# A change to a kernel

A Trainium2 kernel in Tile. Each change is traced through the code before it is run; then its result is given, and at the end why.

## The inputs

From the reference program:

~~~python
D_MODEL = 1024
BATCH = 1
SEQ = 2048
DEPTH = 2
N_EVEN = (DEPTH + 1) // 2
N_ODD = DEPTH // 2
DN_ALPHA = (2.0 * DEPTH) ** 0.25
DN_BETA = (8.0 * DEPTH) ** -0.25
RNN_WIDTH = D_MODEL // 2
RNN_HEADS = 8
RNN_HEAD_DIM = RNN_WIDTH // RNN_HEADS
CONV_WIDTH = 4
RG_C = 8.0
MLA_HEADS = 8
MLA_NOPE = 64
MLA_ROPE = 32
MLA_V = 64
MLA_Q_RANK = D_MODEL // 4
MLA_KV_RANK = D_MODEL // 8
MLA_WIDTH = MLA_HEADS * MLA_V
ROPE_THETA = 10000.0
Q_BLOCK = 128
AB_WIDTH = RNN_WIDTH + MLA_WIDTH
AB_IN = RNN_WIDTH + AB_WIDTH + MLA_Q_RANK + MLA_KV_RANK + MLA_ROPE
SSD_INNER = 2 * D_MODEL
SSD_HEAD_DIM = 64
SSD_HEADS = SSD_INNER // SSD_HEAD_DIM
SSD_GROUPS = 4
SSD_STATE = 128
SSD_CHUNK = 128
SSD_CONV_DIM = SSD_INNER + 2 * SSD_GROUPS * SSD_STATE
SSD_IN = SSD_INNER + SSD_CONV_DIM + SSD_HEADS
kernel_name = "hybrid_rglru_mla_ssd_deepnorm"
~~~

The reference program's inputs, by name, type and shape:

~~~text
x: float32 [1, 2048, 1024]
positions: int32 [1, 2048]
ab_w_in: float32 [1, 1024, 1952]
ab_conv_w: float32 [1, 4, 512]
ab_conv_b: float32 [1, 512]
ab_gate_a_w: float32 [1, 8, 64, 64]
ab_gate_a_b: float32 [1, 512]
ab_gate_x_w: float32 [1, 8, 64, 64]
ab_gate_x_b: float32 [1, 512]
ab_lambda: float32 [1, 512]
mla_q_norm: float32 [1, 256]
mla_kv_norm: float32 [1, 128]
mla_w_uq: float32 [1, 256, 768]
mla_w_ukv: float32 [1, 128, 1024]
ab_w_out: float32 [1, 1024, 1024]
ab_ln_g: float32 [1, 1024]
ab_ln_b: float32 [1, 1024]
ssd_w_in: float32 [1, 1024, 5152]
ssd_conv_w: float32 [1, 4, 3072]
ssd_conv_b: float32 [1, 3072]
ssd_dt_bias: float32 [1, 32]
ssd_a_log: float32 [1, 32]
ssd_d: float32 [1, 32]
ssd_norm: float32 [1, 2048]
ssd_w_out: float32 [1, 2048, 1024]
ssd_ln_g: float32 [1, 1024]
ssd_ln_b: float32 [1, 1024]
~~~

## The kernel

This version passes the check below. Parts that the changes do not touch are left out, as marked.

~~~python
import math
from contextlib import ExitStack
import concourse.bass as bass
import concourse.tile as tile
from concourse import mybir
F32 = mybir.dt.float32
F32R = mybir.dt.float32r
I32 = mybir.dt.int32
AF = mybir.ActivationFunctionType
ALU = mybir.AluOpType
AX = mybir.AxisListType
P = 128
SEQ = 2048
DM = 1024
CH = 512
NCH = SEQ // CH
KB = DM // P
NT = SEQ // P
ALPHA = (2.0 * 2) ** 0.25
NEG = -2.0 ** 100
SCALE = 96 ** -0.5
C_ID, C_TRI, C_ONE = 0, 128, 256
C_FREQ, C_PH, C_TURN = 384, 416, 448
NCST = 480
V_CW, V_CB, V_BA, V_BX, V_LAM, V_QN, V_KN = 0, 16, 20, 24, 28, 32, 34
NV0 = 35
GROUPS = [(pr, c, e) for pr in range(4) for c in ((3, 1, 0, 2) if pr == 3 else (3, 2, 1, 0)) for e in range(2)]
EL, TL, LAG, SLACK = 3, 1, 5, 4
GL, GT, RT = 3, 3, 5
DONE, AT, ST, LA = 3, 1, 2, 2
VB = 2
SP, F1, F2 = 4, 6, 3
VISITS = ([(t, (0,)) for t in range(F1 + F2)] + [(t, (1,)) for t in range(F1 + F2)]
          + [(t, (0, 1)) for t in range(F1 + F2, NT)])
XS = (2, 3, 6, 7, 8, 9, 4, 5, 0, 1)
class K:
    def __init__(self, tc, A, out, dbg=None):
        self.tc, self.nc, self.A, self.out, self.dbg = tc, tc.nc, A, out, dbg or {}
        self.defer = []
        self.unit = 0
    def later(self, lag, fn):
        self.defer.append((self.unit + lag, fn))
    def tick(self):
        self.unit += 1
        while True:
            due = [d for d in self.defer if d[0] <= self.unit]
            if not due:
                return
            d = due[0]
            self.defer.remove(d)
            d[1]()
    def flush(self):
        while self.defer:
            self.tick()
    def flush_of(self, *names):
        while True:
            due = sorted((d for d in self.defer if any(n in d[1].__qualname__ for n in names)), key=lambda d: d[0])
            if not due:
                return
            self.defer.remove(due[0])
            due[0][1]()
    def load_at(self, at, slot, src, lag=3, eng=None, rows=None):
        nc, box = self.nc, []
        eng = eng or (nc.vector, nc.gpsimd)
        def read():
            st = self.stp.tile([P, 1024], F32, tag="st", name="st")
            nc.sync.dma_start(out=st, in_=src)
            box.append(st)
        def split():
            dst = self.W[:, slot] if isinstance(slot, int) else slot
            hi, lo = dst[:, 0:1024], dst[:, 1024:2048]
            if rows is not None:
                for k in range(2):
                    h, w = slice(512 * k, 512 * k + 512), rows[:, k:k + 1]
                    nc.scalar.activation(out=hi[:, h], in_=box[0][:, h], func=AF.Copy, scale=w)
                    nc.vector.scalar_tensor_tensor(out=lo[:, h], in0=box[0][:, h], scalar=w, in1=hi[:, h].bitcast(F32),
                                                   op0=ALU.mult, op1=ALU.subtract)
                return
            if eng[0] is nc.vector:
                nc.scalar.copy(hi, box[0])
            else:
                nc.gpsimd.tensor_scalar(out=hi, in0=box[0], scalar1=1.0, scalar2=0.0, op0=ALU.mult, op1=ALU.add)
            for k in range(2):
                h = slice(512 * k, 512 * k + 512)
                self.lo(eng[k], lo[:, h], box[0][:, h], hi[:, h])
        self.later(at + lag, split)
        if at:
            self.later(at, read)
        else:
            read()
    def psum(self):
        return self.pp.tile([P, 512], F32, tag="ps", name="ps")
    def lo(self, eng, out, src, hi):
        eng.tensor_tensor(out=out, in0=src, in1=hi.bitcast(F32), op=ALU.subtract)
    def mm3(self, ps, terms):
        n = len(terms)
        for i, ((ah, al), (bh, bl)) in enumerate(terms):
            if i and i % 4 == 0:
                self.tick()
            self.nc.tensor.matmul(ps, ah, bh, start=(i == 0), stop=False)
            self.nc.tensor.matmul(ps, ah, bl, start=False, stop=False)
            self.nc.tensor.matmul(ps, al, bh, start=False, stop=(i == n - 1))
    def load_w(self, slot, src):
        nc = self.nc
        st = self.stp.tile([P, 1024], F32, tag="st", name="st")
        nc.sync.dma_start(out=st, in_=src)
        hi, lo = self.W[:, slot, 0:1024], self.W[:, slot, 1024:2048]
        nc.scalar.copy(hi, st)
        self.lo(nc.gpsimd, lo, st, hi)
    def ktile(self, idx):
# ... lines 111 to 113 left out
    def run(self):
        nc, tc, A = self.nc, self.tc, self.A
        with ExitStack() as ctx:
# ... lines 117 to 137 left out
            D["li"] = dp.tile([len(GROUPS), 512], F32, name="d_li")
# ... lines 139 to 181 left out
    def layer0(self):
# ... lines 183 to 205 left out
        with ExitStack() as c2:
            self.at = c2.enter_context(tc.tile_pool(name="at", bufs=1))
            self.prp = lambda: c2.enter_context(tc.tile_pool(name="pr", bufs=2))
# ... lines 209 to 362 left out
    def load_wc(self, s, at=1):
# ... lines 364 to 374 left out
        self.later(at + 2, split)
        self.later(at, read)
# ... lines 377 to 495 left out
    def qkv_begin(self):
# ... lines 497 to 513 left out
        def kunit(pr, c):
            ps = self.psum()
            self.mm3(ps, [((self.wkv[:, 0, pr * 128:pr * 128 + 128], self.wkv[:, 1, pr * 128:pr * 128 + 128]),
                           (cT[c][:, 0, 2], cT[c][:, 1, 2]))])
            def post():
# ... lines 519 to 521 left out
                nc.sync.dma_start(out=self.D["k"][pr, c].bitcast(F32), in_=hl.bitcast(F32))
            self.later(1, post)
        for kb in range(2):
# ... lines 525 to 534 left out
    def phase_qkv(self):
# ... lines 536 to 559 left out
        for n, (pr, c, e) in enumerate(GROUPS):
            if n < 8:
                self.attn_kv(n)
            qunit(2 * pr + e, c)
# ... lines 564 to 571 left out
    def load_k(self, pr, kc, e):
        r = slice(64 * e, 64 * e + 64)
        self.nc.sync.dma_start(out=self.ring[r, 4 * e + kc, :].bitcast(F32),
                               in_=self.D["k"][pr, kc, r].bitcast(F32).rearrange("p s n -> p (s n)"))
# ... lines 576 to 581 left out
    def load_q(self, n):
        pr, c, e = GROUPS[n]
        self.qst[n] = self.stp.tile([P, 512], F32, tag="st", name="st")
        self.nc.sync.dma_start(out=self.qst[n], in_=self.D["q"][2 * pr + e, c])
# ... lines 586 to 589 left out
    def phase_attn(self):
        nc, A, p, v = self.nc, self.A, self.at, self.nc.vector
        vv = self.W[:, 0:8, :].rearrange("p h (k n) -> p h k n", n=128)
        ring, D = self.ring, self.D
        N = len(GROUPS)
        im = self.im
        ptx = p.tile([P, 2, 1024], F32R, name="ptx")
        g, li, y = (p.tile([P, 512], F32, name=k) for k in ("g", "li", "y"))
        half = lambda e: slice(64 * e, 64 * e + 64)
        mx = [p.tile([P, 12], F32, name=f"mx{i}") for i in range(6)]
        sms = [p.tile([P, 8], F32, name=f"ls{i}") for i in range(4)]
        prp = self.prp()
        prob, sums, accs = {}, {}, {}
        ready, flow = [], []
        end = [lambda: None, lambda: None]
        def scores(n, i):
            pr, c, e = GROUPS[n]
            q = ring[:, 8 + n % 2, :]
            qh, ql = q[:, i * 128:i * 128 + 128], q[:, 512 + i * 128:512 + i * 128 + 128]
            m, banks = mx[(4 * n + i) % 6], {}
            nm = m[:, 4:5] if c else m[:, 0:1]
            if i == 0:
                sums[n] = sms[n % 4]
            ls = sums[n]
            def bank(kc):
                nw = 512 if kc < c else 128 * (i + 1)
                ps = self.psum()
                k = ring[:, 4 * e + kc, :]
                nc.tensor.matmul(ps[:, 0:nw], qh, k[:, 0:nw], start=True, stop=False)
                nc.tensor.matmul(ps[:, 0:nw], qh, k[:, 512:512 + nw], start=False, stop=False)
                nc.tensor.matmul(ps[:, 0:nw], ql, k[:, 0:nw], start=False, stop=kc < c)
                if kc == c:
                    nc.tensor.matmul(ps[:, nw - 128:nw], im[:, 0], im[:, 1], start=False, stop=True)
                v.tensor_reduce(out=m[:, kc:kc + 1], in_=ps[:, 0:nw], axis=AX.X, op=ALU.max, negate=True)
                banks[kc] = ps, nw
                if kc == 0:
                    if c:
                        v.tensor_reduce(out=nm, in_=m[:, 0:c + 1], axis=AX.X, op=ALU.min)
                    for b in range(c + 1):
                        self.later(b + EL, lambda b=b: expo(c - b))
            def expo(b):
                if n not in prob:
                    while ready and ready[0][0] < n - 1:
                        trans()
                    prob[n] = prp.tile([P, 7424], F32, tag="pr", name="pr")
                ps, nw = banks[b]
                o = 512 * c * i + 64 * i * (i + 1) + 512 * b
                acc = m[:, 6 + b:7 + b] if c else ls[:, i:i + 1]
                nc.scalar.activation(out=prob[n][:, o:o + nw], in_=ps[:, 0:nw], func=AF.Exp, bias=nm, accum_out=acc)
                if b == 0:
                    if i == 3:
                        ready.extend((n, kb) for kb in range(4 * c + 4))
                    self.later(1, total)
            def total():
                if c:
                    v.tensor_reduce(out=ls[:, i:i + 1], in_=m[:, 6:7 + c], axis=AX.X, op=ALU.add)
                if i == 3:
                    v.reciprocal(out=ls[:, 4:8], in_=ls[:, 0:4])
                    sums.pop(n)
                    self.later(1, lambda: nc.sync.dma_start(out=D["li"][n].rearrange("(i p) -> p i", p=P), in_=ls[:, 4:8]))
            return [lambda kc=kc: bank(kc) for kc in range(c, -1, -1)]
        def trans():
            n, kb = ready.pop(0)
            pr, c, e = GROUPS[n]
            i0 = max(0, kb - 4 * c)
            ps = self.psum()
            for i in range(i0, 4):
                o = 512 * c * i + 64 * i * (i + 1) + kb * 128
                nc.tensor.transpose(ps[:, i * 128:i * 128 + 128], prob[n][:, o:o + 128], self.ident)
            self.cnt += 1
            k = self.cnt % 6
            hl = self.W[:, 8 + k // 2, k % 2 * 1024:k % 2 * 1024 + 1024] if k < 4 else ptx[:, k - 4]
            hl = hl.rearrange("p (s n) -> p s n", s=2)
            w = slice(128 * i0, 512)
            self.later(TL, lambda: nc.scalar.copy(hl[:, 0, w], ps[:, w]))
            self.later(TL + 1, lambda: self.lo(v, hl[:, 1, w], ps[:, w], hl[:, 0, w]))
            flow.append((n, kb, hl, w))
            if kb == 4 * c + 3:
                prob[n] = None
            if len(flow) > LAG:
                pv()
            self.tick()
        def pv():
            n, kb, hl, w = flow.pop(0)
            pr, c, e = GROUPS[n]
# ... lines 675 to 681 stand in the diff
            acc = accs[n]
            for s in range(2):
                nc.tensor.matmul(acc[:, w], vv[:, 2 * pr + e, kb], hl[:, s, w],
                                 start=(kb == 0 and s == 0), stop=(kb == nkb - 1 and s == 1))
            if kb == nkb - 1:
                r, o = half(e), half(1 - e)
                def copy():
                    nc.scalar.copy(y[r], acc[o])
                def gate():
                    nc.gpsimd.tensor_tensor(out=g[r], in0=g[r], in1=li[r], op=ALU.mult)
                def add():
                    v.tensor_tensor(out=y[r], in0=y[r], in1=acc[r], op=ALU.add)
                    accs.pop(n)
                def fin():
                    nc.gpsimd.tensor_tensor(out=y[r], in0=y[r], in1=g[r], op=ALU.mult)
                def store():
                    nc.sync.dma_start(out=D["y0"][4 * c:4 * c + 4, r, 4 + pr, :].rearrange("t p n -> p t n"),
                                      in_=y[r].rearrange("p (t n) -> p t n", n=P))
                self.later(1, copy)
                self.later(2, add)
                left = [gate, fin, store]
                def upto(k):
# ... lines 704 to 710 stand in the diff
            su = [b for i in range(4) for b in scores(n, i)]
            for i, s in enumerate(su):
                s()
                self.tick()
                if i == 1 and n + 1 < N:
                    self.split_q(n + 1)
                if i == 2 and n + 2 < N:
                    self.load_q(n + 2)
                for _ in range(-(-len(ready) // (len(su) - i + SLACK))):
                    trans()
            if pr < 3:
                self.load_k(pr + 1, c, e)
            k = n - (N - 9)
            if 0 <= k < 6:
                self.load_at(0, k, A["wo0"][k], 7, (nc.gpsimd, nc.gpsimd))
        k, old, ws = 0, True, []
        def last_w(i):
            nc.scalar.copy(self.W[:, 6 + i, 0:1024], ws[i])
            self.lo(v, self.W[:, 6 + i, 1024:2048], ws[i], self.W[:, 6 + i, 0:1024])
        def read_w():
            for i in range(2):
                ws.append(self.stp.tile([P, 1024], F32, tag="st", name="st"))
                nc.sync.dma_start(out=ws[i], in_=A["wo0"][6 + i])
        todo = [(0, read_w), (1, lambda: [self.out0_load(tt) for tt in range(4)]),
                (6, lambda: self.out0_split(0)), (8, lambda: self.out0_split(1))]
        while ready or flow or any(d[1].__qualname__.endswith("expo") for d in self.defer):
            while todo and todo[0][0] <= k:
                todo.pop(0)[1]()
            if old and k > 3 and not any(x[0] < N - 1 for x in ready + flow):
                old = False
                self.later(2, lambda: last_w(0))
            k += 1
            if ready:
                trans()
            else:
                if flow:
                    pv()
                self.tick()
        for _, fn in todo:
            fn()
        if old:
            last_w(0)
        last_w(1)
        ps = self.out0_ps = [self.psum(), self.psum()]
        for hf in range(2):
            self.out0_mm(ps[hf], 0, hf, 0, 4)
            self.tick()
        for hf in range(2):
            self.out0_mm(ps[hf], 0, hf, 4, 8)
            self.tick()
    def out0_load(self, tt):
        self.nc.sync.dma_start(out=self.ring[:, 6 + tt % 4, :].bitcast(F32),
                               in_=self.D["y0"][tt].rearrange("p k n -> p (k n)"))
    def out0_split(self, tt):
        nc, r = self.nc, 2 * (tt % 3)
        src = self.ring[:, 6 + tt % 4, :].bitcast(F32)
        nc.scalar.copy(self.ring[:, r, :], src)
        for k, eng in enumerate((nc.vector, nc.gpsimd)):
            h = slice(512 * k, 512 * k + 512)
            self.lo(eng, self.ring[:, r + 1, h], src[:, h], self.ring[:, r, h])
    def out0_mm(self, ps, tt, half, k0, k1):
        r, n0 = 2 * (tt % 3), half * 512
        for kb in range(k0, k1):
            ah, al = (self.ring[:, r + s, kb * 128:kb * 128 + 128] for s in range(2))
            bh, bl = self.W[:, kb, n0:n0 + 512], self.W[:, kb, 1024 + n0:1536 + n0]
            self.nc.tensor.matmul(ps, ah, bh, start=(kb == 0), stop=False)
            self.nc.tensor.matmul(ps, ah, bl, start=False, stop=False)
            self.nc.tensor.matmul(ps, al, bh, start=False, stop=(kb == KB - 1))
    def phase_out0(self, p):
        nc, A, D = self.nc, self.A, self.D
        gb = p.tile([P, 2, DM], F32, name="gb", bufs=1)
        nc.sync.dma_start(out=gb, in_=A["ln0"].partition_broadcast(P))
        xs = {}
        def load_x(tt):
            x = p.tile([P, DM], F32, tag="x", name="x", bufs=4)
            nc.sync.dma_start(out=x, in_=A["x"][tt * P:tt * P + P, :])
            xs[tt] = x, p.tile([P, 20], F32, tag="bn", name="bn", bufs=4)
        def unit(tt, half):
            if tt == 0:
                ps = self.out0_ps[half]
# ... lines 791 to 854 left out
        for kb in range(KB):
# ... lines 856 to 913 left out
    def ssd_weights(self):
        A = self.A
        for s, at in ((6, 1), (7, 1), (8, 4), (9, 5), (0, 7), (1, 8), (2, 10), (3, 11)):
            self.load_at(at, self.wslot(s), A["w1"][0, s])
# ... lines 918 to 920 left out
        for kb in kbs:
            self.nc.sync.dma_start(out=self.xslot(n, kb).bitcast(F32),
                                   in_=self.D["x1T"][n % NCH, :, kb].bitcast(F32).rearrange("p s n -> p (s n)"))
    def phase_ssd(self, ctx):
# ... lines 925 to 1005 left out
        def step(n, j, t0):
# ... lines 1007 to 1082 left out
                    v.tensor_tensor(out=y, in0=y, in1=R["py"], op=ALU.add)
# ... lines 1084 to 1114 left out
            for at, fn in ((-4, prep), (-1, expo), (0, turn), (0, spread), (2, split), (4, products), (4, out), (5, products2), (5, state),
                           (6, norm), (8, scale), (10, back), (10, store), (12, write)):
                self.later(t0 + at, fn)
# ... lines 1118 to 1131 left out
        for n in range(N):
# ... lines 1133 to 1137 left out
            if c == NCH - 1 and g + 1 < 4:
                for s, at in ((4, 1), (5, 2), (6, 6), (7, 10), (8, 14), (0, 16), (1, 19), (2, 21), (3, 24), (9, 26)):
                    self.load_at(at, self.wslot(s), A["w1"][g + 1, s])
# ... lines 1141 to 1160 left out
    def out1_weights(self):
# ... lines 1162 to 1164 left out
        for k, (sl, at) in enumerate(((4, 5), (5, 8), (6, 9), (0, 12), (1, 13), (2, 15), (3, 16), (8, 18), (9, 19), (7, 21))):
            self.o1w[k] = self.W[:, sl]
            self.load_at(at, sl, self.A["wo1"][k], rows=self.nw[:, 2 * (k % 8):2 * (k % 8) + 2])
# ... lines 1168 to 1184 left out
        for kb in range(16):
# ... lines 1186 to 1360 left out
~~~

## The check

Each version is built for the chip and then run in the instruction-level simulator with its race detector on. The run must end, and the outputs must be finite and agree with the reference within bounds. A version can fail by a data race, a semaphore race, a deadlock, NaN or inf, wrong values, a read of memory that it has not written, or a refusal by the build. The simulator fills memory that was never written with NaN and refuses most reads of bytes that still belong to an earlier tile. Tile gives a tile its slot at its first write; tiles of one tag take their slots in the order in which the code first writes them, while other ready work may be reordered; a deadlock over slots is found when the kernel is built.

## Change 1, to the kernel above

~~~diff
--- before.py
+++ after.py
@@ -675,7 +675,7 @@
             nkb = 4 * c + 4
             if kb == 0:
                 accs[n] = self.psum()
-            if kb == max(0, nkb - 8):
+            if kb == max(3, nkb - 8):
                 end[e]()
                 nc.sync.dma_start(out=li[half(e)], in_=D["li"][n].partition_broadcast(64))
                 nc.sync.dma_start(out=g[half(e)], in_=D["sg"][pr, half(e), c * 512:c * 512 + 512])
@@ -704,7 +704,7 @@
                     while len(left) > k:
                         left.pop(0)()
                 end[e] = lambda: upto(0)
-                for at, k in ((4, 2), (6, 1), (10, 0)):
+                for at, k in ((4, 2), (6, 1), (10, 0)) if c else ((8, 2), (10, 1), (14, 0)):
                     self.later(at, lambda k=k: upto(k))
         for n in range(N):
             pr, c, e = GROUPS[n]
~~~

### Trace

1. The diff.
- Hunk 1: the `end[e]()` call and the DMAs into `li[half(e)]` and `g[half(e)]` move from `kb == max(0, nkb-8)` to `max(3, nkb-8)`. With nkb = 4, 8, 12, 16 the trigger goes 0, 0, 4, 8 → 3, 3, 4, 8. It touches tiles `li`, `g` and DRAM `D["li"]`, `D["sg"]`.
- Hunk 2: for c = 0, gate, fin and store move from +4, +6, +10 to +8, +10, +14 units. It touches `y`, `g`, `li` and the DRAM store to `D["y0"][0:4, r, 4+pr, :]`. No shape, tag or bank changes.

2. Does each group still reach the trigger exactly once? For c = 0, kb runs 0..3, so kb = 3 hits, in the same `pv` as `kb == nkb - 1`. The `if` with `end[e]()` stands first, and `left`/`end[e]` are rebound later in that call. The old closure is therefore flushed before the new one exists. Closed.

3. Is `D["li"][n]` written before it is read? Its DMA is deferred from `total`, about two units after the last expo. The read now comes three `pv` calls later than before, so the margin grows. Closed by `self.later(1, lambda: nc.sync.dma_start(out=D["li"][n]...`.

4. Can the loads overwrite `li`/`g` before the previous gate and fin of the same half? `end[e]()` runs `upto(0)` on the previous closure just before the two DMAs. `copy` into `y[r]` comes at least one unit later still, after the previous store was traced. Within a group, gate +8, fin +10 and store +14 follow add +2. Closed.

5. Who reads what the delayed store writes? For c = 0, `store` writes `D["y0"][0:4, r, 4+pr]`. The tail has `(1, lambda: [self.out0_load(tt) for tt in range(4)])`, reading all of `D["y0"][0..3]`. The last c = 0 groups come from `(3, 1, 0, 2) if pr == 3`: n = 28, 29 are c = 0 and n = 30, 31 are c = 2. Is the store of n = 29 traced before the tail's k = 1?

6. Units, n = 30. Group 29 makes 4 ready entries, plus a small leftover of older ones. With 12 steps and at least one `trans` per step while `ready` is non-empty, these drain within n = 30 (by about step 4). `flow` then holds five entries: (28,3), (29,0), (29,1), (29,2), (29,3).

7. Units, n = 31. The last bank of n = 30 runs at unit U in step 11 and defers `expo(0)` to U + 2 + EL = U+5. With `ready` empty each step ticks once: step 11 ends at U+1, and n = 31 steps 0, 1, 2, 3 reach U+2, U+3, U+4, U+5. Twelve entries appear in step 3's tick. The trans count is ceil(12/(12-3+4)) = 1, then ceil(11/12) = 1, and so on: one per step for steps 3..11, giving (30,0)..(30,8). Each pops one flow entry: (28,3) at step 3, (29,3) at step 7.

8. Let `pv(29,3)` run at unit W. Its trans ends at W+1. Steps 8, 9, 10, 11 each make two ticks: W+3, W+5, W+7, W+9. Tail k = 0 runs `read_w`, then a `trans` with a tick to W+10. At k = 1 `out0_load(0..3)` is issued, at W+10. The old store, due at W+10, ran in exactly that preceding tick, so the old code met this with no slack. The new store is due at W+14, four ticks after the load.

9. Could something flush it earlier? `end[1]()` for this closure is next called in `pv(31, 4)`, since c = 2 gives trigger 4. At k = 1 groups 30's entries are still in `flow` and `ready`, so this is much later. `out0_load` contains no flush; it only starts a DMA. `split_q` is left out and is not shown to tick, `load_q` is printed and does not tick, and missing the bound would need four additional ticks. Group 28's store is due 8 units earlier than 29's, at W+6, before the load.

10. Consequence: the DMAs of `D["y0"][0..3]` are traced before the store to partitions 64..127, block 7. Tile derives dependencies from code order, so it makes the late store wait for the load (WAR) instead of the reverse. Therefore no race arises; the load reads bytes nobody in the printed code has written. The allocation of `y0` is left out, but block 4+3 for half 1 is written only by this store in the printed lines. The bytes then enter `ring` and `out0_split`, and would carry NaN into the output projection.

11. Remaining places: the c = 0 groups with pr < 3 are followed by c = 3 groups, long enough for +14, and `y0` is not read then. The new engine/operand legality is unchanged: same instructions, same memories. `gate` on GpSimd uses SBUF only.

12. Weighing: steps 2 to 4 close. Step 8 is fixed by trace order, hence certain on every schedule: a DRAM read of never-written bytes at `out0_load`. NaN in the output would be its later symptom. The forecast is a failure by reading unwritten memory.

Verdict before the run: it reads memory that it has not written, or goes out of bounds (chance of passing: 6 in 100).

### Result

The version produced NaN or inf.

~~~text
NonfiniteError: d_y0_72 has 8192 nan elements, 6.25%
~~~

## Trying a fix

Steps 8 and 10 found it: `store` of group 29 is traced after `out0_load(0..3)`. The `d_y0_72` figures fit: 8192 is 64 partitions times 128 columns, and 6.25% is one half-block of 131072 elements. The repair must trace that store before the load.

~~~diff
--- before.py
+++ after.py
@@ -732,5 +732,5 @@
                 ws.append(self.stp.tile([P, 1024], F32, tag="st", name="st"))
                 nc.sync.dma_start(out=ws[i], in_=A["wo0"][6 + i])
-        todo = [(0, read_w), (1, lambda: [self.out0_load(tt) for tt in range(4)]),
+        todo = [(0, read_w), (1, lambda: end[1]()), (1, lambda: [self.out0_load(tt) for tt in range(4)]),
                 (6, lambda: self.out0_split(0)), (8, lambda: self.out0_split(1))]
         while ready or flow or any(d[1].__qualname__.endswith("expo") for d in self.defer):
~~~

At k = 1 `end[1]` still holds group 29's closure, so `upto(0)` traces its store before the four loads. Its `add`, due at W+2, has long run, and group 31 has not reached its trigger. The deferred call at W+14 then finds `left` empty. No tile, bank or tick is added. The remaining risk is a second fault hidden behind the NaN, which weighs little since the later delays elsewhere are flushed by `end[e]()`. Chance of passing: 91 in 100.

The patched version passed the check.

The run confirms that tracing group 29's store before the four tail loads is enough; it was not run on a chip. The patch cures the fault. It gives up the last four units of that one store's delay, while its gate and fin keep +8 and +10 and the other c = 0 groups keep all three. Hunk 1 was not tested alone. Group 28's store needs no such call, being due at W+6.

## Why change 1 failed

Tile takes the order of a DRAM write and a DRAM read from the code, and a deferred `store` enters the code only when its tick or `end[e]()` runs it. A load traced earlier therefore never waits for it.

Before the change the +10 store ran in the very tick to W+10, with no slack before the loads.

A chip would be harmed: the program itself reads before it writes, so `out0_mm` gets bytes that are not group 29's result (not run).

The trace in hindsight. The cause was forecast rightly, but step 12 put the failure as a read of never-written bytes with NaN "its later symptom"; the run reported NaN in `d_y0_72` itself. Step 8 decided it: load at W+10, store at W+14, recounted and correct.

Step 3 is false in "three `pv` calls later than before, so the margin grows" where it is taken for every group: this holds for c = 0 and 1, while c = 2 and 3 keep triggers 4 and 8 and their old margin.

Step 6's "by about step 4" is a guess, since the backlog was never counted; only emptiness by the end of n = 30 is needed. Step 9 leaned on left-out `split_q` lines. The result fits both: one half-block is missing, as a late group 29 and a timely group 28 (W+6) require.

To carry over. When a deferred store in a Tile kernel is given a longer lag, count the ticks from the call that defers it to the first load of the bytes that it writes, because a load that needs those bytes must come after the store in code order. Where the count falls short, a flush of the store just before the load is enough, provided that what computes its bytes has been traced before it, as `add` had here.
